# A change to a kernel

A Trainium2 kernel in raw Bass. Each change is traced through the code before it is run; then its result is given, and at the end why.

## The inputs

From the reference program:

~~~python
D_MODEL = 2048
BATCH = 1
SEQ = 256
DEPTH = 1
DEC_BATCH = 8
DEC_SEQ = 1
PAST_LEN = 2048
PAGE_SIZE = 128
D_MIX = D_MODEL
D_HGRN = D_MIX // 2
HGRN_DK = 128
HGRN_DV = 128
HGRN_HEADS = D_HGRN // HGRN_DV
D_FORGET = HGRN_HEADS * HGRN_DK
D_POOL = D_MIX - D_HGRN
POOL_WINDOWS = (2, 4, 8, 16)
N_POOL = len(POOL_WINDOWS)
D_PG = D_POOL // N_POOL
POOL_BUF = max(POOL_WINDOWS) - 1
D_IN = 2 * D_FORGET + 2 * D_HGRN + D_POOL
D_FF = -(-(8 * D_MODEL) // (3 * 256)) * 256
PLE_DIM = 256
CHUNK = 16
EPS = 1e-6
kernel_name = "hymba_hgrn2_multiscale_pool_decoder"
_drawn_inputs = setup_inputs
def setup_inputs(seed: int = 0) -> dict:
    key = jax.random.key(seed)
    ks = jax.random.split(key, 20)
    f32 = jnp.float32
    def nrm(k, shape, scale):
        return jax.random.normal(k, shape, f32) * scale
    def gain(k, shape):
        return 1.0 + 0.02 * jax.random.normal(k, shape, f32)
    return {
        'x_prompt': nrm(ks[0], (BATCH, SEQ, D_MODEL), 1.0),
        'x_sample': nrm(ks[1], (DEC_BATCH, DEC_SEQ, D_MODEL), 1.0),
        'state_hgrn': nrm(ks[2], (DEPTH, DEC_BATCH, HGRN_HEADS, HGRN_DK, HGRN_DV), 0.5),
        'state_pool': nrm(ks[3], (DEPTH, DEC_BATCH, POOL_BUF, D_POOL), 1.0),
        'p_prompt': nrm(ks[4], (DEPTH, BATCH, SEQ, PLE_DIM), 1.0),
        'p_sample': nrm(ks[5], (DEPTH, DEC_BATCH, DEC_SEQ, PLE_DIM), 1.0),
        'g_mix': gain(ks[6], (DEPTH, D_MODEL)),
        'w_in': nrm(ks[7], (DEPTH, D_MODEL, D_IN), D_MODEL ** -0.5),
        'lb_logits': nrm(ks[8], (DEPTH, D_FORGET), 0.5),
        'g_head': gain(ks[9], (DEPTH, HGRN_DV)),
        'w_pool': nrm(ks[10], (DEPTH, N_POOL, D_PG, D_PG), D_PG ** -0.5),
        'pool_scale': gain(ks[11], (DEPTH, D_POOL)),
        'w_out': nrm(ks[12], (DEPTH, D_MIX, D_MODEL), D_MIX ** -0.5),
        'g_ffn': gain(ks[13], (DEPTH, D_MODEL)),
        'w_gate_up': nrm(ks[14], (DEPTH, D_MODEL, 2 * D_FF), D_MODEL ** -0.5),
        'w_down': nrm(ks[15], (DEPTH, D_FF, D_MODEL), D_FF ** -0.5),
        'w_ple': nrm(ks[16], (DEPTH, PLE_DIM, D_MODEL), PLE_DIM ** -0.5),
        'g_ple': gain(ks[17], (DEPTH, D_MODEL)),
        'w_ple_gate': nrm(ks[18], (DEPTH, D_MODEL, D_MODEL), D_MODEL ** -0.5),
        'g_final': gain(ks[19], (D_MODEL,)),
    }
def setup_inputs(seed=0):
    import zlib
    import numpy as np
    out = dict(_drawn_inputs(seed))
    spreads = {}
    factors = {'g_head': 7.106, 'pool_scale': 5.444, 'g_ffn': 4.746, 'g_ple': 7.438, 'g_final': 2.91}
    for name, (base, spread) in spreads.items():
        noise = np.random.default_rng([zlib.crc32(name.encode()), seed]).standard_normal(out[name].shape)
        drawn = base * np.exp(spread * noise) if base else spread * noise
        out[name] = __import__('jax').numpy.asarray(drawn.astype(out[name].dtype))
    for name, factor in factors.items():
        out[name] = (out[name] * factor).astype(out[name].dtype)
    return out
~~~

## The kernel

This version passes the check below. Parts that the changes do not touch are left out, as marked.

~~~python
from contextlib import ExitStack
import numpy as np
import concourse.bass as bass
from concourse import mybir
ALU = mybir.AluOpType
ACT = mybir.ActivationFunctionType
F32 = mybir.dt.float32
F16 = mybir.dt.float16
U8 = mybir.dt.uint8
P = 128
D = 2048
KT = D // P
SEQ = 256
NSAMP = 8
TOK = SEQ + NSAMP
HEADS = 8
DK = 128
PAIRS = HEADS // 2
QUADS = HEADS // 4
# ... lines 20 to 23 left out
FT = DFF // P
EPS = 1e-6
LEVELS = 8
COLS = 512
BLOCK_KT = 2
TPG = COLS // P
RAW_SLOTS = 4
HL_SLOTS = 8
AHEAD = 4
# ... lines 33 to 43 left out
VEC_AT = {}
# ... lines 45 to 47 left out
class Stage:
    def __init__(self, prev, groups, bpg, closed=False, vstep=None, after_pad=0, dmas=1,
                 narrow=False, by_block=False, tpg=TPG):
        self.dmas, self.narrow = dmas, narrow
        self.groups, self.bpg, self.closed, self.after_pad = groups, bpg, closed, after_pad
# ... lines 53 to 66 left out
    def block(self, i, j):
        return i * self.bpg + (self.b0 + j)
    def raw_slot(self, j):
        return (self.v0 + j) % RAW_SLOTS
    def hl_slot(self, j, half=0):
        return (self.v0 + half * self.vstep + j) % HL_SLOTS
# ... lines 73 to 103 left out
S_FFN = Stage(S_FFN0, DFF // 256 - 1, 8, by_block=True)
S_DOWN = Stage(S_FFN, D // 256, FT // 4, vstep=FT // 4 + 1, by_block=True, tpg=2)
S_GATE = Stage(S_DOWN, 4, 8, after_pad=1, narrow=True)
# ... lines 107 to 111 left out
IN_HALF = (0, 0, 0, 1, 1, 1, 0, 1, 0, 1)
IN_GATED = (0, 1, 3, 4, 6, 7)
# ... lines 114 to 124 left out
VEC_K, EXP_K = 8, 10
FFN_SPLITS = (6, 9, 12)
# ... lines 127 to 135 stand in the diff
EARLY_SPLITS = (2, 4, 6, 8, 10, 12, 14)
X_SCALED = 4
# ... lines 138 to 144 left out
JOBS = [("xs", "dve"), ("xq", "dve"), ("vec", "dve")]
# ... lines 146 to 191 left out
JOB = {name: n for n, (name, _) in enumerate(JOBS)}
JOB_BANKS = 4
# ... lines 194 to 198 left out
def drain_of(name):
    return JOBS[JOB[name]][1], drained_value(JOB[name])
def build(nc, io):
    with ExitStack() as ctx:
        def sb(name, shape, dt=F32):
            return ctx.enter_context(nc.sbuf_tensor(name, shape, dt))
# ... lines 205 to 212 stand in the diff
        big = sb("big", [P, 6 * HEADS * TOK])
        hid = sb("hid", [P, KT * TOK])
        n_hi = nrm[:, 0:KT * TOK // 2].bitcast(F16).rearrange("p (k t) -> p k t", t=TOK)
        n_lo = nrm[:, KT * TOK // 2:].bitcast(F16).rearrange("p (k t) -> p k t", t=TOK)
# ... lines 217 to 231 left out
        FFW = FT * TOK // 2
        ff_hi = big[:, 0:FFW].bitcast(F16).rearrange("p (k t) -> p k t", t=TOK)
        ff_lo = big[:, FFW:2 * FFW].bitcast(F16).rearrange("p (k t) -> p k t", t=TOK)
# ... lines 235 to 240 left out
        spare = xe[:, KT * TOK:]
# ... lines 242 to 256 left out
        win = [xe[:, 2048 + 544 * n:2592 + 544 * n].rearrange("p (h t) -> p h t", h=2) for n in range(2)]
        u_last = xe[0:POOL_BUF + NSAMP, 3136:4160]
# ... lines 259 to 280 stand in the diff
        masks = sb("masks", [P, MASKS], U8)
        rcnt = sb("rcnt", [P, 4, 16])
        win_sel = sb("win_sel", [NSAMP * POOL_BUF, 4, NSAMP])
        vec = sb("vec", [P, NVEC])
        gm8 = sb("gm8", [P, KT])
# ... lines 286 to 306 stand in the diff
        xs_sq = mix[:, 0:KT * NSAMP].rearrange("p (k b) -> p k b", b=NSAMP)
        xs_n = mix[:, KT * NSAMP:2 * KT * NSAMP].rearrange("p (k b) -> p k b", b=NSAMP)
        xs_ssq = mix[:, 2 * KT * NSAMP:2 * KT * NSAMP + NSAMP]
        idle16 = hi[:, HL_SLOTS - 1, 0:TOK]
        acc = ctx.enter_context(nc.psum_tensor("acc", [P, TPG, 512], F32))
        wrk = ctx.enter_context(nc.psum_tensor("wrk", [P, JOB_BANKS, 512], F32))
# ... lines 313 to 326 left out
        hi_done, lo_done, used = sem("hi_done"), sem("lo_done"), sem("used")
        acc_done, acc_free = sem("acc_done"), sem("acc_free")
        gate_ready = sem("gate_ready")
        job_done = sem("job_done")
# ... lines 331 to 339 left out
        sq_ready, mean_ready, rstd_ready, xn_ready = sem("sq_ready"), sem("mean_ready"), sem("rstd_ready"), sem("xn_ready")
# ... lines 341 to 343 left out
        sf_out = sem("sf_out")
# ... lines 345 to 349 left out
        e_rstd, e_ready, osq_ready, kv4_ready, xn_bc, rs_final = sem("e_rstd"), sem("e_ready"), sem("osq_ready"), sem("kv4_ready"), sem("xn_bc"), sem("rs_final")
# ... lines 351 to 354 left out
        t_ready, sum_ready, p1_ready, up_chain, ff_hi_ready = (
            sem(n) for n in ("t_ready", "sum_ready", "p1_ready", "up_chain", "ff_hi_ready"))
        down_sums, down_p1, h_ready, nh_ready = (sem(n) for n in ("down_sums", "down_p1", "h_ready", "nh_ready"))
# ... lines 358 to 376 left out
        block = ctx.enter_context(nc.Block())
# ... lines 378 to 447 left out
        def _(pool):
# ... lines 449 to 451 left out
            for name, n in VEC_ROWS:
                at = VEC_AT[name][0]
# ... lines 454 to 505 left out
        def _(act):
            def split(st, i, j, half=0):
                act.wait_ge(landed[st.raw_slot(j)], 16 * st.landed(i, j))
                b = st.block(i, j)
                if not (isinstance(b, int) and b < HL_SLOTS):
                    act.wait_ge(used, b - st.hl_before(i, j) + 1)
                nc.scalar.activation(hi[:, st.hl_slot(j, half), :], raw[:, st.raw_slot(j), :], ACT.Copy,
                                     scale=WSCALE).then_inc(hi_done, 1)
# ... lines 514 to 525 left out
            def group(st, i, evac, nxt=None, between=None, done=AHEAD, late=0):
                for j in range(done, st.bpg):
                    split(st, i, j)
                    if between and j == AHEAD + 1:
                        between()
                if nxt is None:
                    for j in range(AHEAD - late):
                        split(st, i + 1, j)
                else:
                    for j in range(min(AHEAD, nxt.bpg)):
                        split(nxt, 0, j)
                evac()
                for j in range(AHEAD - late, AHEAD):
                    split(st, i + 1, j)
# ... lines 540 to 606 left out
            def quad_part(c, r):
# ... lines 608 to 623 left out
                elif r in (20, 21):
# ... lines 625 to 629 left out
                    for h in range(2):
                        for a in range(2):
                            nc.scalar.activation((a32, tg32)[h][:, a, 0:P], o_ps[:, h, a, :], ACT.Square,
                                                 accum_out=ss_o[:, 2 * p + h, a:a + 1])
                    nc.scalar.activation(o_tok[:, 2 * p:2 * p + 2], o_ps, ACT.Copy).then_inc(drained["act"], 1)
                elif r == 22:
# ... lines 636 to 645 stand in the diff
                    wait_job(f"kv_{p}")
                    if p:
                        wait_job(f"ou_{p - 1}_3")
                    nc.scalar.activation(kv_smp, wrk[:, JOB[f"kv_{p}"] % JOB_BANKS, :].bitcast(F16)
# ... lines 650 to 667 left out
            def square_h(i):
                for n in range(TPG):
                    act.wait_ge(acc_free, S_OUT_P[i].tile(0, n) + 1)
                    act.wait_ge(out_chain, i * TPG + (n + 1))
                    nc.scalar.activation(gate_t[:, n, :], h_all[:, i * TPG + n, :], ACT.Square).then_inc(hsq_ready, 1)
            for b in range(MIX_END):
# ... lines 674 to 692 left out
                if b == PD_HI_AT:
                    act.wait_ge(pool_ready, len(WINDOWS))
                    act.wait_ge(pd_ready, 1)
# ... lines 696 to 705 stand in the diff
            act.wait_ge(acc_free, S_PLE.t0)
            act.wait_ge(buf_stored, 16 * 3)
            for j in range(4):
# ... lines 709 to 714 left out
                if j == 0:
                    act.wait_ge(mean_ready, 4)
                    nc.scalar.activation(rs[:], rs[:], ACT.Sqrt).then_inc(rstd_ready, 1)
# ... lines 718 to 746 left out
            def next_high(i):
                act.wait_ge(h_ready, i + 1)
                at = bass.ds(i * 2, 2)
                nc.scalar.activation(n_hi[:, at, :], h_all[:, at, :], ACT.Copy, scale=HSCALE).then_inc(nh_ready, 1)
            def down_group(i, half, nxt, first=False):
                for j in range(4, S_DOWN.bpg):
# ... lines 753 to 755 left out
                    if first and j == 5:
                        act.wait_ge(mean_ready, 5)
                        nc.scalar.activation(rstd_bc, rstd_bc, ACT.Sqrt).then_inc(rstd_ready, 1)
# ... lines 759 to 765 left out
                if not first:
                    act.wait_ge(used, S_DOWN.block(i, S_DOWN.bpg - 1) + (1 if nxt is S_DOWN else 0))
                    nc.scalar.activation(comb[:, 0:HALF_T], banks[half].p1, ACT.Copy).then_inc(down_p1, 1)
            down_group(0, 0, S_DOWN, first=True)
            down_group(1, 1, S_DOWN)
            with act.Fori(1, S_DOWN.groups // 2 - 1) as i:
                down_group(i * 2, 0, S_DOWN)
# ... lines 773 to 779 stand in the diff
            last = S_GATE.groups - 1
            def y_taken(c):
                nc.scalar.activation(y_tok[:, 1, y_cols(c)], y_bank(act, f"yp_{c}_1")[:, 0:len(Y_GROUPS[c]) * P], ACT.Copy)\
                    .then_inc(drained["act"], 1)
            def late_sigmoid(n, cols, value):
                act.wait_ge(tail_acc, value)
                src = acc[:, late_bank(n, cols), cols]
                nc.scalar.activation(gate_t[:, n, cols], src, ACT.Sigmoid, scale=C_H).then_inc(tail_sig, 1)
# ... lines 788 to 798 left out
            act.wait_ge(mean_ready, 6)
            nc.scalar.activation(rs[:, 1:3], rs[:, 1:3], ACT.Sqrt).then_inc(rstd_ready, 1)
# ... lines 801 to 814 left out
        def _(dve):
            links = [0]
            stt, ts, tt = nc.vector.scalar_tensor_tensor, nc.vector.tensor_scalar, nc.vector.tensor_tensor
            def link(ins):
                if isinstance(ins, str):
                    dve.wait_ge(drained["dve"], drain_of(ins)[1])
                    return
                links[0] += 1
                ins.then_inc(chain, 1)
                dve.wait_ge(chain, links[0])
            def split(st, i, j, half=0):
                dve.wait_ge(hi_done, st.block(i, j) + 1)
                stt(lo[:, st.hl_slot(j, half), :], raw[:, st.raw_slot(j), :], WSCALE, hi[:, st.hl_slot(j, half), :],
                    ALU.mult, ALU.subtract).then_inc(lo_done, 1)
            def group(st, i, evac, nxt=None, between=None, done=AHEAD, late=0):
                later = [(st, i, j) for j in range(done, st.bpg)]
                later += [(st, i + 1, j) for j in range(AHEAD - late)] if nxt is None else \
                    [(nxt, 0, j) for j in range(min(AHEAD, nxt.bpg))]
                for n, s in enumerate(later):
                    split(*s)
                    if between:
                        between(n)
                evac()
                for j in range(AHEAD - late, AHEAD):
                    split(st, i + 1, j)
            def wait_job(name):
                dve.wait_ge(job_done, job_value(name))
            def newton(r, v, tmp):
                link(stt(tmp, r, -0.5, r, ALU.mult, ALU.mult))
                link(tt(tmp, tmp, v, ALU.mult))
                return stt(r, tmp, 1.5, r, ALU.add, ALU.mult)
# ... lines 846 to 856 left out
            def drain(ins, name):
                ins.then_inc(drained["dve"], 1)
                return name
            def bank(name):
                return wrk[:, JOB[name] % JOB_BANKS, :]
# ... lines 862 to 887 left out
            def v(name):
                at, n = VEC_AT[name]
# ... lines 890 to 908 left out
            tt(n_lo[:, :, SEQ:TOK], xs_n, n_hi[:, :, SEQ:TOK], ALU.subtract).then_inc(ns_ready, 1)
            for k in range(KT):
# ... lines 911 to 917 left out
                drain(stt(n_lo[:, k, 0:SEQ], bank(f"n1_{k}")[:, 0:SEQ], gm8[:, k:k + 1], n_hi[:, k, 0:SEQ],
                          ALU.mult, ALU.subtract), f"n1_{k}")
            def constants():
                dve.wait_ge(rstd_ready, 2)
# ... lines 922 to 924 left out
                for l in range(LEVELS - 2):
                    for a in range(2):
                        at, n = P + 2 * (P - (P >> l)) + a * (64 >> l), 64 >> l
# ... lines 928 to 930 left out
                link(last)
                nc.vector.tensor_copy(masks[:, P:], masks_f[:, P:]).then_inc(masks_ready, 1)
                link(nc.vector.reciprocal(lbt[:, 2, :], lbt[:, 1, :]))
# ... lines 934 to 940 stand in the diff
                    link(ts(pt_hi[:, k, :], bank(f"pt_{k}")[:, 0:TOK], NSCALE, None, ALU.mult))
                    drain(stt(pt_lo[:, k, :], bank(f"pt_{k}")[:, 0:TOK], NSCALE, pt_hi[:, k, :],
                              ALU.mult, ALU.subtract), f"pt_{k}")
# ... lines 944 to 947 left out
            def evict_in(i):
                if i not in IN_GATED:
                    return
                gate0, at = IN_GATED.index(i) * TPG, TPG * IN_HALF[i]
                for n in range(TPG):
# ... lines 953 to 963 left out
                    else:
                        stt(sg_all[:, k, :], acc[:, n, 0:TOK], C_N, gate_t[:, n, :], ALU.mult, ALU.mult).then_inc(acc_free, 1)
            def halves(x, l):
                return x.rearrange("p h (n s k) -> p h n s k", s=2, k=1 << l)
            def level(c, l):
# ... lines 969 to 978 left out
                for x, first in ((q, 1), (k, 0)):
                    for a in range(2):
                        at, own, other = slice(a * n, (a + 1) * n), first ^ a, 1 - (first ^ a)
# ... lines 982 to 1021 left out
            def take_scores(c, l):
# ... lines 1023 to 1031 left out
                for a in range(2):
                    at = P + 2 * (P - (P >> l)) + a * n
# ... lines 1034 to 1126 left out
            for b in range(MIX_END):
# ... lines 1128 to 1156 left out
                if b == BUF_AT:
                    wait_job("sb")
                    drain(nc.vector.tensor_copy(sb_sum[:].rearrange("p k b -> p (k b)"), bank("sb")[:, 0:64]), "sb")
                if b == U_LAST_AT[1]:
                    sample_windows()
                if b in WINDOW_AT:
# ... lines 1163 to 1180 stand in the diff
                if b in O_NORM_AT:
                    h = 2 * O_NORM_AT.index(b)
# ... lines 1183 to 1186 left out
                if b - 1 in O_MIX_AT:
                    wait_job(f"sf_{QUADS - 1}")
# ... lines 1189 to 1197 stand in the diff
                if b in range(X_TURN_AT, X_TURN_AT + KT // 2):
                    ks = slice(2 * (b - X_TURN_AT), 2 * (b - X_TURN_AT) + 2)
# ... lines 1200 to 1211 left out
            ts(diag_smp, ident[0:NSAMP, 0:NSAMP], rs[0:NSAMP, 2:3], None, ALU.mult).then_inc(diag_ready, 1)
# ... lines 1213 to 1258 left out
            def ff_low(i):
                dve.wait_ge(ff_hi_ready, i + 1)
                at = bass.ds(i * 2, 2)
                tt(ff_lo[:, at, :], a32[:], ff_hi[:, at, :], ALU.subtract).then_inc(ff_ready, 1)
# ... lines 1263 to 1277 left out
            def token_sums_down(f, cs, n):
                c, m = cs[n], len(cs)
                if f >= 2:
                    base = 4 + (0 if cs is T_SOON else 4 * len(T_SOON))
                    dve.wait_ge(t_ready, base + (0 if f == 2 else 2 * m) + n + 1)
                a, b = DOWN_T[c]
# ... lines 1284 to 1299 stand in the diff
                weight_sums(s_sum[u], S_FFN.hl_slot(4 + 2 * u), f, sum_ready, i * (3 * NPAIRS) + 3 * FAST_PAIRS.index(u))
            def down_sum(i, half, u, f):
# ... lines 1302 to 1309 stand in the diff
                dve.wait_ge(esum_ready, i * 2 + 1)
                tt(e_ssq, e_ssq, e_sq, ALU.add).then_inc(esum_ready, 1)
# ... lines 1312 to 1325 left out
            split(S_FFN, 0, AHEAD - 1)
            for f in range(2, 4):
                token_sums_ffn(f)
            for n in range(2):
                dve.wait_ge(state_out[n], 16 * PAIRS)
            def ffn_group(i, nxt, i_nxt, between=None):
                def sums(u, f):
                    if u in FAST_PAIRS:
                        up_sums(i, u, f)
                split(S_FFN, i, 4)
# ... lines 1336 to 1365 left out
            def next_low(i):
                dve.wait_ge(nh_ready, i + 1)
                at = bass.ds(i * 2, 2)
                stt(n_lo[:, at, :], h_all[:, at, :], HSCALE, n_hi[:, at, :], ALU.mult, ALU.subtract).then_inc(n_ready, 2)
            def scale_e(i):
                e = e_all[:, bass.ds(i * 2, 2), :]
                tt(e, e, rstd_bc.unsqueeze(1).to_broadcast([P, 2, TOK]), ALU.mult).then_inc(e_ready, 2)
# ... lines 1373 to 1406 left out
            def down_first():
# ... lines 1408 to 1413 left out
                for f in range(2):
                    for n in range(len(T_LATE)):
                        token_sums_down(f, T_LATE, n)
                split(S_DOWN, 0, 10)
                split(S_DOWN, 1, 0, 1)
                for f in range(2, 4):
# ... lines 1420 to 1426 stand in the diff
                def sums(u, fs=range(3)):
                    for f in fs:
                        down_sum(i, half, u, f)
                def ahead(j):
                    if nxt:
# ... lines 1432 to 1456 stand in the diff
            with dve.Fori(1, S_DOWN.groups // 2 - 1) as i:
                down_group(i * 2, 0)
                down_group(i * 2 + 1, 1)
            down_group(S_DOWN.groups - 2, 0)
            down_group(S_DOWN.groups - 1, 1, nxt=S_GATE)
            last_evac()
            def gate_tile(i, n, summed=True):
# ... lines 1464 to 1467 left out
                dve.wait_ge(acc_free, S_GATE.tile(i, n) + 1)
                tt(h, h, tg32[:, 0, :], ALU.add).then_inc(gate_chain, 1)
                dve.wait_ge(gate_chain, (i * TPG + n) * 3 + 1)
                tt(h_sq, h, h, ALU.mult).then_inc(gate_chain, 1)
                if summed:
# ... lines 1473 to 1478 stand in the diff
            g_ple = vec[:, at:at + n]
            gf = VEC_AT["g_final"][0]
            g_fin = vec[:, gf:gf + KT]
            def gained(i, ns=range(TPG)):
                for n in ns:
# ... lines 1484 to 1493 stand in the diff
                drain(nc.vector.tensor_copy(y_tok[:, 0, y_cols(c)], y_bank(dve, f"yp_{c}_0")[:, 0:n]), f"yp_{c}_0")
            def late_tile(n, cols, sig, at, summed):
                dve.wait_ge(tail_sig, sig)
                h, t, sq = tile_of(h_all, last_gate, n)[:, cols], tg32[:, 0, cols], h_sq[:, cols]
                stt(t, gate_t[:, n, cols], one(g_ple, last_gate, n), tile_of(e_all, last_gate, n)[:, cols],
                    ALU.mult, ALU.mult).then_inc(tail_chain, 1)
                dve.wait_ge(tail_chain, at + 1)
                tt(h, h, t, ALU.add).then_inc(tail_chain, 1)
                dve.wait_ge(tail_chain, at + 2)
                tt(sq, h, h, ALU.mult).then_inc(tail_chain, 1)
                if summed:
                    dve.wait_ge(tail_chain, at + 3)
                    tt(h_ssq[:, cols], h_ssq[:, cols], sq, ALU.add).then_inc(tail_chain, 1)
            def late_gain(n, toks):
                h = tile_of(h_all, last_gate, n)[:, toks]
                ts(h, h, one(g_fin, last_gate, n), None, ALU.mult).then_inc(hg_part, 1)
            def late_rstd(name, at, n, cols, value):
                v, r = ss[:, cols], rs[:, cols]
                wait_job(name)
                link(drain(ts(v, bank(name)[:, 0:n], 1.0 / D, EPS, ALU.mult, ALU.add), name))
                nc.vector.reciprocal(r, v).then_inc(mean_ready, 1)
                dve.wait_ge(rstd_ready, at)
                newton(r, v, rt[:, 0:n]).then_inc(rs_final, 1)
                dve.wait_ge(rs_final, value)
            def scaled(a, cols):
                ts(y_tok[:, a, cols], y_tok[:, a, cols], rs[:, a:a + 1], None, ALU.mult).then_inc(y_scaled, 1)
# ... lines 1520 to 1526 stand in the diff
            gained(last_gate, (0,))
            y_taken(1)
            gate_tile(last_gate, 1)
            gained(last_gate, (1,))
            y_taken(2)
            dve.wait_ge(gate_chain, (last_gate * TPG + 2) * 3)
# ... lines 1533 to 1536 left out
            tt(smp_sums.rearrange("p (b k) -> p b k", k=KT), both[0], both[1], ALU.add).then_inc(tail_chain, 1)
# ... lines 1538 to 1540 left out
            tt(h_smp.rearrange("p (b k) -> p b k", k=KT), h_all[:, :, SEQ:TOK].rearrange("p k b -> p b k"),
               g_fin.unsqueeze(1).to_broadcast([P, NSAMP, KT]), ALU.mult).then_inc(hg_part, 1)
# ... lines 1543 to 1555 left out
        def _(pe):
# ... lines 1557 to 1570 left out
            def stream(st, i, x_hi, x_lo, ready=None, layout=None, sigmoid_frees=False, woven=None, blocks=None):
                for j in range(blocks or st.bpg):
# ... lines 1573 to 1580 left out
                    for n in (j // 2,) if narrow else range(TPG):
# ... lines 1582 to 1590 left out
                        for kk in range(8 if narrow else BLOCK_KT):
                            at, kt = layout(j, n, kk) if layout else (kk * COLS + n * P, BLOCK_KT * j + kk)
                            if narrow:
                                at, kt = kk * P, 8 * (j % 2) + kk
# ... lines 1595 to 1682 left out
            def sample_kv(p):
                pe.wait_ge(kv4_ready, p // 2 + 1)
                out = job(f"kv_{p}").bitcast(F16)
                for n in range(8):
                    at = 16 * (p % 2) + 4 * (n % 4)
# ... lines 1688 to 1794 left out
            def sample_jobs(p, r):
# ... lines 1796 to 1800 left out
                elif r == 10:
# ... lines 1802 to 1809 left out
                    last.then_inc(job_done, 1)
                    yield
            def buffer_sums():
# ... lines 1813 to 1815 left out
                for k in range(8):
                    last = mm(out[:, k * NSAMP:(k + 1) * NSAMP], buf_tok[:, k * P:(k + 1) * P], win_sel[:, k // 2, :],
                              start=True, stop=True)
                    if k == 7:
                        last.then_inc(job_done, 1)
                    yield
            def last_u(n):
                pe.wait_ge(acc_free, (9 + n) * TPG)
                out = job(f"ut_{n}")
                for k in range(4):
                    last = nc.tensor.transpose(out[0:POOL_BUF + NSAMP, k * P:(k + 1) * P],
                                               u_all[:, 4 * n + k, SEQ - POOL_BUF:TOK], ident[:])
                    if k == 3:
                        last.then_inc(job_done, 1)
                    yield
# ... lines 1831 to 1837 stand in the diff
                pe.wait_ge(xn_o, 4 * (j + 1))
                for n in range(4):
                    last = nc.tensor.transpose(out[:, n * P:(n + 1) * P], o_tok[:, 2 * j + n // 2, n % 2, :],
                                               backwards(ident[:]) if n % 2 else ident[:])
                    if n == 3:
                        last.then_inc(job_done, 1)
# ... lines 1844 to 1877 left out
            def token_sums(name, summed, value):
# ... lines 1879 to 1883 left out
                last.then_inc(job_done, 1)
            def sum_h(j):
                if j == 1:
                    token_sums("hs", out_chain, TPG + KT)
                if j == 2:
# ... lines 1889 to 1891 left out
                    mm(out[:, SEQ:TOK], ones[0:NSAMP, :], diag_smp, start=True, stop=True).then_inc(job_done, 1)
            stream(S_PLE, 0, pt_hi, pt_lo, ready=sum_h, layout=lambda j, n, kk: (kk * COLS + n * P, kk))
            def ffn_ready(j):
                pe.wait_ge(n_ready, j + 1)
                pe.wait_ge(n_odd, j + 1)
# ... lines 1897 to 1912 stand in the diff
                    for a in range(2):
                        mm(out, left(0, a), right(1, a), start=begin and a == 0 and out is b.p1, stop=False,
                           skip_group_check=True)
                        last = mm(out, left(1, a), right(0, a), start=False, stop=end and a == 1, skip_group_check=True)
                return last
            def ffn_block(i, j):
                pe.wait_ge(lo_done, S_FFN.block(i, j) + 1)
                slot, up, jj = S_FFN.hl_slot(j), j // 4, j % 4
                fast = up and j // 2 - 2 in FAST_PAIRS
                for m in range(2):
# ... lines 1923 to 1927 left out
                    for kk in range(4):
                        at, kt = kk * 256 + m * P, 4 * jj + kk
# ... lines 1930 to 1948 left out
            mm(out[:, 0:TOK], ones[:], e_ssq, start=True, stop=True).then_inc(job_done, 1)
# ... lines 1950 to 1952 left out
            def down_block(i, half, j, plain, final=False):
                pe.wait_ge(lo_done, S_DOWN.block(i, j) + 1)
# ... lines 1955 to 1958 left out
                slot, b = S_DOWN.hl_slot(j, half), last_banks if final else banks[half]
                fast = not plain and any(j - a in (0, 1) for a in DOWN_PAIRS)
                end = j == S_DOWN.bpg - 1
                for m in range(2):
                    out = (b.a, b.b)[m][:, 0:TOK]
                    for kk in range(4):
                        at, kt = kk * 256 + m * P, 4 * j + kk
                        wh, wl = hi[:, slot, at:at + P], lo[:, slot, at:at + P]
                        mm(out, wh, ff_hi[:, kt, :], start=j == 0 and kk == 0, stop=False, skip_group_check=True)
                        if not fast:
                            mm(out, wh, ff_lo[:, kt, :], start=False, stop=False, skip_group_check=True)
                            last = mm(out, wl, ff_hi[:, kt, :], start=False, stop=end and kk == 3, skip_group_check=True)
                    if final and end and m == 0:
                        last.then_inc(half_done, 1)
# ... lines 1973 to 1981 stand in the diff
            def down_group(i, half, plain=False, final=False):
                for j in range(S_DOWN.bpg):
                    down_block(i, half, j, plain, final)
# ... lines 1985 to 1991 left out
            def y_transposes(c):
                ks = Y_GROUPS[c]
                pe.wait_ge(hg_ready, ks[-1] + 1)
                for a in range(2):
                    out = job(f"yp_{c}_{a}")
                    for n, k in enumerate(ks):
                        last = nc.tensor.transpose(out[:, n * P:(n + 1) * P], h_all[:, k, a * P:(a + 1) * P], ident[:])
                        if k == ks[-1]:
                            last.then_inc(job_done, 1)
                        yield
            stream(S_GATE, 0, n_hi, n_lo, ready=lambda j: pe.wait_ge(n_ready, KT // 2 + 2 * j + 2))
            with pe.Fori(1, S_GATE.groups - 1) as i:
                stream(S_GATE, i, n_hi, n_lo, sigmoid_frees=True)
            last_gate = S_GATE.groups - 1
            stream(S_GATE, last_gate, n_hi, n_lo, sigmoid_frees=True, blocks=2 * LATE_TILES[0],
                   woven=lambda j: y_transposes(Y_AT.index(j)) if j in Y_AT else iter(()))
            def late_pass(n, cols, small):
                out = acc[:, late_bank(n, cols), cols]
                pe.wait_ge(gate_ready, SIG_GATE + last_gate * TPG + (n + 1 - TPG if cols is LATE_COLS else n - 1))
                for j in (2 * n, 2 * n + 1):
                    pe.wait_ge(lo_done, S_GATE.block(last_gate, j) + 1)
                    for kk in range(8):
                        kt, slot = 8 * (j % 2) + kk, S_GATE.hl_slot(j)
# ... lines 2015 to 2048 left out
            sums, turns = job("yb"), job("yp_3_0")
# ... lines 2050 to 2089 left out
def kernel(**inputs):
# ... lines 2091 to 2093 left out
    arrays, io = {}, {}
    given = {n: np.ascontiguousarray(inputs[n]) for n in _INS} | _constants()
    for name, a in given.items():
        arrays[f"in_{name}_dram"] = a
        io[name] = nc.dram_tensor(f"in_{name}_dram", a.shape, mybir.dt.from_np(a.dtype), kind="ExternalInput").ap()
    for name, shape in _OUTS:
        io[name] = nc.dram_tensor(f"out_{name}_dram", shape, F32, kind="ExternalOutput").ap()
# ... lines 2101 to 2103 left out
~~~

## The check

Each version is built for the chip and then run in the instruction-level simulator with its race detector on. The run must end, and the outputs must be finite and agree with the reference within bounds. A version can fail by a data race, a semaphore race, a deadlock, NaN or inf, wrong values, a read of memory that it has not written, or a refusal by the build. The simulator fills memory that was never written with NaN and refuses most reads of bytes that still belong to an earlier tile. The race detector takes semaphore waits and drains, with what follows from them, as order. Queue order serves between TensorE's matmuls and transposes, except in the row-tile case below; on another engine it does not order a compute instruction's write after an earlier compute instruction's read, whatever the distance. It also counts as data races, when nothing orders them, two engines on one PSUM bank and 32-partition quadrant, reads included; two matmuls from different row tiles of one tiling mode into one bank and quadrant; and two Pool instructions in which different Q7 cores both read or both write the same 16 partitions, the cores being counted from each operand's start partition. A wait on an engine's compute instruction covers its earlier compute instructions. Most reads of SBUF or PSUM bytes last written under another tensor's name are refused, padding included.

## Change 1, to the kernel above

~~~diff
--- before.py
+++ after.py
@@ -127,9 +127,9 @@
 HALF_T = TOK // 2
 FAST_PAIRS = (0, 1)
 NPAIRS = len(FAST_PAIRS)
-DOWN_PAIRS = (2, 4, 6, 8)
-DOWN_T = ((0, 8), (8, 10), (10, 12), (12, 13), (13, 14), (14, 15), (15, 16))
-T_SOON, T_LATE = (1, 3), (0, 2, 4, 5, 6)
+DOWN_PAIRS = (0, 2, 4, 6, 8)
+DOWN_T = ((0, 8), (8, 10), (10, 12), (12, 14), (14, 15), (15, 16), (16, 17), (17, 18), (18, 19), (19, 20))
+T_SOON, T_LATE = (1, 3, 6, 7, 8), (0, 2, 4, 5, 9)
 DOWN_SUMS = 3 * len(DOWN_PAIRS)
 IDLE_MMS = (37, 9, 2, 10, 6, 3)
 HALF_D = D // 2
@@ -205,8 +205,8 @@
         def sem(name):
             return ctx.enter_context(nc.semaphore(name))
         raw = sb("raw", [P, RAW_SLOTS, BLOCK_KT * COLS])
-        hl = sb("hl", [P, 2, HL_SLOTS * BLOCK_KT * COLS], F16)
-        hi, lo = (hl[:, n, :].rearrange("p (s c) -> p s c", s=HL_SLOTS) for n in range(2))
+        hl = sb("hl", [P, HL_SLOTS, 2, BLOCK_KT * COLS], F16)
+        hi, lo = (hl[:, :, n, :] for n in range(2))
         nrm = sb("nrm", [P, KT * TOK])
         mix = sb("mix", [P, KT * TOK])
         xe = sb("xe", [P, 3 * D])
@@ -259,22 +259,20 @@
         kv_wide = [xe[:, n:n + 1024].bitcast(F16).rearrange("p (s c r) -> p s c r", s=2, r=32) for n in (3136, 1024)]
         sb_sum = sb("sb_sum", [P, 8, NSAMP])
         state = sb("state", [P, 2, NSAMP, P])
-        s16 = sb("s16", [P, 2, NSAMP, P], F16)
+        s16_all = sb("s16_all", [P, 8 * TOK], F16)
+        s16 = s16_all[:, 0:2 * NSAMP * P].rearrange("p (a b v) -> p a b v", a=2, b=NSAMP)
         t16 = mix[:, :].bitcast(F16).rearrange("p (h f q t) -> p h f q t", h=2, f=4, t=HALF_T)
         s_hi = (s16[:, 0], xe[:, 512:1024].bitcast(F16).rearrange("p (b v) -> p b v", b=NSAMP))
         s_lo = (s16[:, 1], mix[:, 3584:4096].bitcast(F16).rearrange("p (b v) -> p b v", b=NSAMP))
         q16 = sb("q16", [P, HEADS, NSAMP, 2], F16)
-        s_final = sb("s_final", [P, 4, P])
+        sf_all = sb("sf_all", [P, 2 * TOK])
+        s_final = sf_all[:, 0:4 * P].rearrange("p (h v) -> p h v", h=4)
         o_tok = sb("o_tok", [P, HEADS, 2, P])
-        s_sum = [x.bitcast(F16).rearrange("p (f h q c) -> p f h q c", f=4, h=2, c=P)
+        s_sum = [x.bitcast(F16).rearrange("p (f n c) -> p f n c", f=4, c=P)
                  for x in (state[:].rearrange("p h b v -> p (h b v)"), o_tok[:].rearrange("p h a v -> p (h a v)"))]
         gate_t = sb("gate_t", [P, TPG, TOK])
         a32 = sb("a32", [P, 2, TOK])
         tg32 = sb("tg32", [P, 2, TOK])
-        dt16 = [x.bitcast(F16) for x in (mix[:, :], big[:, 2 * FFW:2 * FFW + 4 * TOK], spare[:, 660:660 + 4 * TOK])]
-        dt16 += [s16[:].rearrange("p a b v -> p (a b v)")[:, 0:4 * TOK]]
-        dt16 += [x.rearrange("p a t -> p (a t)").bitcast(F16) for x in (a32[:], tg32[:], gate_t[:, 0:2])]
-        dt16 = [x.rearrange("p (h f q t) -> p h f q t", h=2, f=4, t=HALF_T) for x in dt16]
         ident = sb("ident", [P, P])
         ones = sb("ones", [P, P])
         ident16 = sb("ident16", [P, P], F16)
@@ -286,21 +284,25 @@
         gf8 = sb("gf8", [P, KT])
         gh8 = sb("gh8", [P, 1])
         ps8 = sb("ps8", [P, 8])
-        lbt = sb("lbt", [P, 4, 8])
-        nomlb = sb("nomlb", [P, 8])
+        mixed = sb("mixed", [P, TOK])
+        at = [0, 64, 128, 192, 208, 224, 256, 264]
+        o_smp, o_sq, o_ms, ss_o, rs_o, lbt, nomlb = (mixed[:, a:b] for a, b in zip(at, at[1:]))
+        o_smp, o_sq, o_ms = (x.rearrange("p (h b) -> p h b", b=NSAMP) for x in (o_smp, o_sq, o_ms))
+        ss_o, rs_o = (x.rearrange("p (h a) -> p h a", a=2) for x in (ss_o, rs_o))
+        lbt = lbt.rearrange("p (n k) -> p n k", k=8)
         ss = sb("ss", [P, 3])
         rs = sb("rs", [P, 3])
         rt = sb("rt", [P, HEADS * 2])
-        ss_o = sb("ss_o", [P, HEADS, 2])
-        rs_o = sb("rs_o", [P, HEADS, 2])
-        o_smp = sb("o_smp", [P, HEADS, NSAMP])
-        o_sq = sb("o_sq", [P, HEADS, NSAMP])
-        o_ms = sb("o_ms", [P, HEADS, NSAMP])
-        pt_hi = sb("pt_hi", [P, 2, TOK], F16)
-        pt_lo = sb("pt_lo", [P, 2, TOK], F16)
+        pt_all = sb("pt_all", [P, 4 * TOK], F16)
+        pt_hi, pt_lo = (pt_all[:, 2 * n * TOK:2 * (n + 1) * TOK].rearrange("p (k t) -> p k t", t=TOK) for n in range(2))
+        dt16 = [x.bitcast(F16) for x in (mix[:, :], big[:, 2 * FFW:2 * FFW + 4 * TOK], spare[:, 660:660 + 4 * TOK])]
+        dt16 += [s16_all[:]]
+        dt16 += [x.rearrange("p a t -> p (a t)").bitcast(F16) for x in (a32[:], tg32[:], gate_t[:, 2:4])]
+        dt16 += [sf_all[:].bitcast(F16), pt_all[:], gate_t[:, 0:2].rearrange("p a t -> p (a t)").bitcast(F16)]
+        dt16 = [x.rearrange("p (h f q t) -> p h f q t", h=2, f=4, t=HALF_T) for x in dt16]
         h_sq, h_ssq = a32[:, 0, :], a32[:, 1, :]
         k_pack = a32[:].rearrange("p a t -> p (a t)")[:, 0:4 * P].rearrange("p (h t) -> p h t", h=4)
-        rstd_bc, smp_sums = gate_t[:, TPG - 1, :], gate_t[:, 0, 0:P]
+        rstd_bc, smp_sums = mixed[:], gate_t[:, 0, 0:P]
         diag, diag_smp = tg32[:, 0, 0:SEQ], tg32[0:NSAMP, 1, 0:NSAMP]
         ss10, rs10, nt10 = (gate_t[:, n, 0:2 + NSAMP] for n in range(3))
         sq_act, sq_dve = gate_t[:, 3, 0:2], gate_t[:, 3, 8:10]
@@ -636,10 +638,10 @@
                     wait_job(f"sf_{c}")
                     if c:
                         act.wait_ge(sf_out, 16 * c)
-                    nc.scalar.activation(s_final[:], wrk[:, JOB[f"sf_{c}"] % JOB_BANKS, :]
+                    nc.scalar.activation(s_final, wrk[:, JOB[f"sf_{c}"] % JOB_BANKS, :]
                                          .rearrange("p (h v) -> p h v", h=4), ACT.Copy).then_inc(drained["act"], 1)
                     act.wait_ge(drained["act"], drain_of(f"sf_{c}")[1])
-                    act.dma_start(io["new_hgrn_prompt"][0, 0, 4 * c:4 * c + 4].rearrange("h d v -> d h v"), s_final[:])\
+                    act.dma_start(io["new_hgrn_prompt"][0, 0, 4 * c:4 * c + 4].rearrange("h d v -> d h v"), s_final)\
                         .then_inc(sf_out, 16)
             def sample_part(p, r):
                 if r == 0:
@@ -696,10 +698,10 @@
                     nc.scalar.activation(pd_hi, pd_all, ACT.Copy, scale=NSCALE).then_inc(pd_hi_ready, 1)
                 if b == ROOT_AT:
                     act.wait_ge(mean_ready, 2)
-                    nc.scalar.activation(rs_o[:], rs_o[:], ACT.Sqrt).then_inc(rstd_ready, 1)
+                    nc.scalar.activation(rs_o, rs_o, ACT.Sqrt).then_inc(rstd_ready, 1)
                 if b == SAMPLE_ROOT_AT:
                     act.wait_ge(mean_ready, 3)
-                    nc.scalar.activation(o_sq[:], o_sq[:], ACT.Sqrt).then_inc(rstd_ready, 1)
+                    nc.scalar.activation(o_sq, o_sq, ACT.Sqrt).then_inc(rstd_ready, 1)
                 if b in O_MIX_AT:
                     mix_high(O_MIX_AT.index(b))
             square_h(OUT_GROUPS - 1)
@@ -773,7 +775,6 @@
                 down_group(i * 2 + 1, 1, S_DOWN)
             down_group(S_DOWN.groups - 2, 0, S_DOWN)
             down_group(S_DOWN.groups - 1, 1, S_GATE)
-            act.wait_ge(e_ready, KT)
             group(S_GATE, 0, lambda: gates(S_GATE, 0, range(TPG), C_H), between=lambda: next_high(S_DOWN.groups - 1))
             with act.Fori(1, S_GATE.groups - 1) as i:
                 group(S_GATE, i, lambda: gates(S_GATE, i, range(TPG), C_H, reuse=True))
@@ -934,7 +935,7 @@
                 link(tt(lbt[:, 2, :], lbt[:, 1, :], lbt[:, 2, :], ALU.mult))
                 link(tt(lbt[:, 0, :], lbt[:, 2, :], lbt[:, 2, :], ALU.subtract))
                 link(ts(lbt[:, 3, :], lbt[:, 0, :], -1.0, 1.0, ALU.mult, ALU.add))
-                link(ts(nomlb[:], lbt[:, 3, :], -1.0, None, ALU.mult))
+                link(ts(nomlb, lbt[:, 3, :], -1.0, None, ALU.mult))
             def ple_tokens():
                 for k in range(2):
                     wait_job(f"pt_{k}")
@@ -1163,18 +1164,18 @@
                     window(WINDOW_AT.index(b))
                 if b == RMS_AT:
                     dve.wait_ge(drained["act"], drain_of(f"o_{PAIRS - 1}")[1])
-                    link(ts(ss_o[:], ss_o[:], 1.0 / P, EPS, ALU.mult, ALU.add))
-                    nc.vector.reciprocal(rs_o[:], ss_o[:]).then_inc(mean_ready, 1)
+                    link(ts(ss_o, ss_o, 1.0 / P, EPS, ALU.mult, ALU.add))
+                    nc.vector.reciprocal(rs_o, ss_o).then_inc(mean_ready, 1)
                 if b == ROOT_AT + 1:
                     dve.wait_ge(rstd_ready, 3)
-                    link(newton(rs_o[:], ss_o[:], rt[:].rearrange("p (h a) -> p h a", a=2)))
+                    link(newton(rs_o, ss_o, rt[:].rearrange("p (h a) -> p h a", a=2)))
                 if b == SAMPLE_AT[-1] + 10:
                     dve.wait_ge(drained["dve"], drain_of(f"os_{PAIRS - 1}")[1])
-                    tt(o_sq[:], o_smp[:], o_smp[:], ALU.mult).then_inc(osq_ready, 1)
+                    tt(o_sq, o_smp, o_smp, ALU.mult).then_inc(osq_ready, 1)
                 if b == SAMPLE_ROOT_AT + 1:
                     dve.wait_ge(rstd_ready, 4)
-                    link(newton(o_sq[:], o_ms[:], gate_t[:, 0, 0:HEADS * NSAMP].rearrange("p (h b) -> p h b", b=NSAMP)))
-                    link(tt(o_smp[:], o_smp[:], o_sq[:], ALU.mult))
+                    link(newton(o_sq, o_ms, gate_t[:, 0, 0:HEADS * NSAMP].rearrange("p (h b) -> p h b", b=NSAMP)))
+                    link(tt(o_smp, o_smp, o_sq, ALU.mult))
                 if b == PD_LO_AT:
                     dve.wait_ge(pd_hi_ready, 1)
                     stt(pd_lo, pd_all, NSCALE, pd_hi, ALU.mult, ALU.subtract).then_inc(pd_ready, 1)
@@ -1189,9 +1190,9 @@
                     mix_low(O_MIX_AT.index(b - 1), O_MIX_AT.index(b - 1) + 1)
                 if b == OSS_AT:
                     wait_job("oss")
-                    link(drain(ts(o_ms[:], bank("oss")[:, 0:64].rearrange("p (h b) -> p h b", b=NSAMP), 1.0 / P,
+                    link(drain(ts(o_ms, bank("oss")[:, 0:64].rearrange("p (h b) -> p h b", b=NSAMP), 1.0 / P,
                                   EPS * Q_UP * Q_UP, ALU.mult, ALU.add), "oss"))
-                    nc.vector.reciprocal(o_sq[:], o_ms[:]).then_inc(mean_ready, 1)
+                    nc.vector.reciprocal(o_sq, o_ms).then_inc(mean_ready, 1)
                 if b == SAMPLE_MIX_AT:
                     sample_mix(0)
                     sample_mix(1)
@@ -1284,16 +1285,14 @@
                 k0 = 4 * DOWN_PAIRS[0]
                 token_sums(dt16[c], ff_both[:, :, k0 + 2 * a:k0 + 2 * b, :], f)
             def weight_sums(s, s0, f, done, n):
-                w = hl[:, :, s0 * BLOCK_KT * COLS:(s0 + 2) * BLOCK_KT * COLS]\
-                    .rearrange("p h (q k m c) -> p h q k m c", k=2, m=2, c=P)
+                w = hl[:, s0:s0 + 2].rearrange("p s h c -> p (s h c)").rearrange("p (n k m c) -> p n k m c", k=2, m=2, c=P)
                 if f == 0:
-                    for k, x in enumerate((w[:, :, :, 1, 1], w[:, :, :, 0, 0])):
-                        last = tt(s[:, k], w[:, :, :, 0, 1], x, ALU.subtract)
-                    last.then_inc(done, 1)
+                    x, y = w[:, :, 0, 0], w[:, :, 0, 1].unsqueeze(1).to_broadcast([P, 2, 8, P])
+                    x = bass.AP(x.tensor, x.offset, [list(x.ap[0]), [3 * P, 2]] + [list(d) for d in x.ap[1:]])
+                    tt(s[:, 0:2], y, x, ALU.subtract).then_inc(done, 1)
                     return
                 dve.wait_ge(done, n + f)
-                x = w[:, :, :, 0, 0] if f == 1 else w[:, :, :, 1, 0]
-                tt(s[:, f + 1], x, s[:, 0 if f == 1 else 2], ALU.subtract).then_inc(done, 1)
+                tt(s[:, f + 1], w[:, :, f - 1, 0], s[:, f], ALU.subtract).then_inc(done, 1)
             def up_sums(i, u, f):
                 if f == 0:
                     dve.wait_ge(lo_done, S_FFN.block(i, 5 + 2 * u) + 1)
@@ -1302,8 +1301,8 @@
                 j = DOWN_PAIRS[u]
                 if f == 0:
                     dve.wait_ge(lo_done, S_DOWN.block(i, j + 1) + 1)
-                    dve.wait_ge(used, S_DOWN.block(i, j - 3 - (S_DOWN.bpg - 8 if u < 2 else 0)) + 1)
-                weight_sums(s_sum[u % 2], S_DOWN.hl_slot(j, half), f, down_sums, (i - 1) * DOWN_SUMS + 3 * u)
+                    dve.wait_ge(used, S_DOWN.block(i, j - 3 - (S_DOWN.bpg - 2 * len(DOWN_PAIRS) if u < 2 else 0)) + 1)
+                weight_sums(s_sum[(u + half) % 2], S_DOWN.hl_slot(j, half), f, down_sums, (i - 1) * DOWN_SUMS + 3 * u)
             def square_e(i):
                 e = tile_of(e_all, i, 0) if isinstance(i, int) else e_all[:, bass.ds(i, 1)].rearrange("p a t -> p (a t)")
                 tt(e_sq, e, e, ALU.mult).then_inc(esum_ready, 1)
@@ -1420,7 +1419,8 @@
                     for n in range(len(T_LATE)):
                         token_sums_down(f, T_LATE, n)
                 split(S_DOWN, 1, 1, 1)
-                scale_e(0)
+                for f in range(3):
+                    down_sum(1, 1, 0, f)
                 for j in range(2, AHEAD):
                     split(S_DOWN, 1, j, 1)
             def down_group(i, half, nxt=None, evac=None):
@@ -1432,25 +1432,28 @@
                         split(nxt, 0, j)
                     else:
                         split(S_DOWN, i + 1, j, 1 - half)
-                sums(0)
                 split(S_DOWN, i, 4, half)
+                sums(1)
                 if evac:
                     evac()
                 else:
                     down_evac(i - 1, 1 - half)
                 split(S_DOWN, i, 5, half)
-                sums(1)
-                for j in range(6, 9):
-                    split(S_DOWN, i, j, half)
-                sums(2, (0,))
+                sums(2)
+                split(S_DOWN, i, 6, half)
+                split(S_DOWN, i, 7, half)
+                sums(3)
+                split(S_DOWN, i, 8, half)
                 next_low(i - 1)
                 split(S_DOWN, i, 9, half)
-                sums(2, (1, 2))
+                sums(4)
                 split(S_DOWN, i, 10, half)
-                sums(3)
                 ahead(0)
-                scale_e(i)
-                for j in range(1, AHEAD):
+                ahead(1)
+                if not nxt:
+                    for f in range(3):
+                        down_sum(i + 1, 1 - half, 0, f)
+                for j in range(2, AHEAD):
                     ahead(j)
             down_first()
             down_group(1, 1, evac=first_evac)
@@ -1473,6 +1476,7 @@
                     dve.wait_ge(gate_chain, (i * TPG + n) * 3 + 2)
                     tt(h_ssq, h_ssq, h_sq, ALU.add).then_inc(gate_chain, 1)
             def evac_gate(i):
+                dve.wait_ge(e_ready, i * TPG + TPG)
                 for n in range(TPG):
                     gate_tile(i, n)
             at, n = VEC_AT["g_ple"]
@@ -1484,10 +1488,13 @@
                     dve.wait_ge(gate_chain, (i * TPG + n) * 3 + 2)
                     h = tile_of(h_all, i, n)[:, 0:SEQ]
                     ts(h, h, one(g_fin, i, n), None, ALU.mult).then_inc(hg_ready, 1)
-            group(S_GATE, 0, lambda: (dve.wait_ge(e_ready, KT), evac_gate(0)),
-                  between=lambda n: next_low(S_DOWN.groups - 1) if n == 1 else None)
+            def behind_split(i, n):
+                if n in (3, 4):
+                    scale_e(i * 2 + n - 3)
+            group(S_GATE, 0, lambda: evac_gate(0),
+                  between=lambda n: next_low(S_DOWN.groups - 1) if n == 1 else behind_split(0, n))
             with dve.Fori(1, S_GATE.groups - 1) as i:
-                group(S_GATE, i, lambda: evac_gate(i), between=lambda n: gained(i - 1) if n == 5 else None)
+                group(S_GATE, i, lambda: evac_gate(i), between=lambda n: gained(i - 1) if n == 5 else behind_split(i, n))
             last_gate = S_GATE.groups - 1
             def y_taken(c):
                 n = len(Y_GROUPS[c]) * P
@@ -1520,7 +1527,10 @@
             split(S_GATE, last_gate, 4)
             gained(last_gate - 1)
             split(S_GATE, last_gate, 5)
+            scale_e(2 * last_gate)
+            scale_e(2 * last_gate + 1)
             y_taken(0)
+            dve.wait_ge(e_ready, KT)
             gate_tile(last_gate, 0)
             split(S_GATE, last_gate, 6)
             split(S_GATE, last_gate, 7)
@@ -1831,7 +1841,7 @@
             def sample_sums():
                 out = job("oss")
                 pe.wait_ge(osq_ready, 1)
-                mm(out[:, 0:64], ones[:], o_sq[:].rearrange("p h b -> p (h b)"), start=True, stop=True).then_inc(job_done, 1)
+                mm(out[:, 0:64], ones[:], o_sq.rearrange("p h b -> p (h b)"), start=True, stop=True).then_inc(job_done, 1)
                 yield
             def o_features(j):
                 out = job(f"ot_{j}")
@@ -1897,16 +1907,16 @@
             stream(S_FFN0, 0, n_hi, n_lo, ready=ffn_ready)
             def corrections(b, slot, s, q, x_hi, x_lo, kt, t, begin, end, done, n):
                 def w(m, k):
-                    return lambda h, a: hl[:, h, slot * BLOCK_KT * COLS + (2 * a + k) * 256 + m * P:][:, 0:P]
+                    return lambda h, a: hl[:, slot, h, (2 * a + k) * 256 + m * P:][:, 0:P]
                 def ws(f):
-                    return lambda h, a: s[:, f, h, q + a, :]
+                    return lambda h, a: s[:, f, 2 * q + 2 * h + a, :]
                 def r(k, c):
                     return lambda h, a: (x_hi, x_lo)[h][:, kt + 2 * a + k, c * HALF_T:(c + 1) * HALF_T]
                 def rs_(f):
                     return lambda h, a: t(h, f, a)
                 for out, left, right, ready in ((b.p2, w(0, 1), r(1, 0), 0), (b.p4, w(1, 1), rs_(3), 0),
-                                                (b.p1, w(0, 0), r(0, 0), 0), (b.p5, ws(0), rs_(0), 1),
-                                                (b.p7, ws(1), rs_(1), 1), (b.p6, ws(2), rs_(2), 2),
+                                                (b.p1, w(0, 0), r(0, 0), 0), (b.p5, ws(1), rs_(0), 1),
+                                                (b.p7, ws(0), rs_(1), 1), (b.p6, ws(2), rs_(2), 2),
                                                 (b.p3, ws(3), r(1, 1), 3)):
                     if ready:
                         pe.wait_ge(done, n + ready)
@@ -1973,9 +1983,9 @@
                 if fast:
                     if j == DOWN_PAIRS[0]:
                         pe.wait_ge(t_ready, 4 + 4 * len(DOWN_T))
-                    u = j // 2 - DOWN_PAIRS[0] // 2
+                    u = (j - DOWN_PAIRS[0]) // 2
                     q = 2 * (j - DOWN_PAIRS[0])
-                    last = corrections(b, slot, s_sum[u % 2], 2 * (j % 2), ff_hi, ff_lo, 4 * j,
+                    last = corrections(b, slot, s_sum[(u + half) % 2], 2 * ((j - DOWN_PAIRS[0]) % 2), ff_hi, ff_lo, 4 * j,
                                        lambda h, f, a: t_piece(q + a)[:, h, f], j == DOWN_PAIRS[0], j == DOWN_PAIRS[-1] + 1,
                                        down_sums, (i - 1) * DOWN_SUMS + 3 * u)
                 last.then_inc(used, 1)
~~~

### Trace

1. The hunks in order.
 - Constants: `DOWN_PAIRS` gains 0; `DOWN_T` has 10 pieces; `T_SOON` and `T_LATE` have 5 each; `DOWN_SUMS` goes from 12 to 15.
 - `hl` becomes `[P, 8, 2, 1024]` F16.
 - `s16`, `s_final`, `pt_hi`/`pt_lo` become views of `s16_all`, `sf_all`, `pt_all`; `s_sum` gets layout `(f n c)`.
 - `o_smp`, `o_sq`, `o_ms`, `ss_o`, `rs_o`, `lbt`, `nomlb` become views of `mixed`; `rstd_bc` moves from `gate_t[:, 3]` to `mixed`. `dt16` has 10 entries.
 - ACT drops `act.wait_ge(e_ready, KT)`.
 - `weight_sums` is rewritten with a hand-built AP; `down_sum` changes its `used` wait and its buffer parity.
 - `down_first` and `down_group` are reordered; `scale_e` moves to the gate stage.
 - PE `corrections` and `down_block` get new indices.

2. Space. `s16_all` has 2112 F16 = 4224 B against 4096; `sf_all` 528 fp32 = 2112 B against 2048; `pt_all` 2112 B, as before. `mixed` is 1056 B and replaces 64+64+64+16+16+32+8 = 264 floats. Growth is 192 B.

3. `mixed` offsets: `at = [0,64,128,192,208,224,256,264]` gives seven slices of widths 64, 64, 64, 16, 16, 32, 8, in the order unpacked. `lbt` `(n k)` with k=8 is 4 by 8. The name `at` is rebound later before use. `o_sq.rearrange("p h b -> p (h b)")` merges contiguous dims. `ss_o[:, 2 * p + h, a:a + 1]` stays `[P,1]`.

4. The pieces: `dt16` indices 0 `mix`, 1 `big`, 2 `spare`, 3 `s16_all`, 4 `a32`, 5 `tg32`, 6 `gate_t[2:4]`, 7 `sf_all`, 8 `pt_all`, 9 `gate_t[0:2]`. A piece holds h2*f4*q*132 elements; 2112 F16 give q = 2112/1056 = 2. `mix` has 4224 fp32 = 8448 F16, so q = 8. `DOWN_T` widths are 8,2,2,2,1,1,1,1,1,1. Indices 1 and 2 take `4*TOK` fp32 = 2112 F16, so q = 2. Index 3 has q = 2, width 2. `a32` has 528 fp32 = 1056 F16, q = 1. `sf_all` 1056 F16, q = 1; `pt_all` declared `4*TOK` F16 = 1056, q = 1. `s16_all` declared `8*TOK` = 2112, q = 2, which fits. This corrects step 2: `s16_all` is 4224 B and `pt_all` 2112 B, both as stated there. Total q is 20 = 5 pairs * 4, matching `t_piece(q + a)` with q up to 2*9 = 18, plus 1.

5. T_SOON writes at 1, 3, 6, 7, 8: `big` tail, `s16_all`, `gate_t[2:4]`, `sf_all`, `pt_all`. Is `sf_all` still being read by the DMA out with `sf_out`? `token_sums_ffn` waits on `state_out`, but the `sf_out` wait stands in lines left out, if any. On the printed lines, `act.wait_ge(sf_out, 16 * c)` with c = 1 covers only the first quad's store; the second store (16 to 32) is read from `sf_all` while DVE later writes `dt16[7]`. In the old kernel `s_final` was not reused, so no wait for `sf_out` >= 32 was needed except at the kernel's end. Which lines could order it? Printed DVE waits before the T_SOON sums include `dve.wait_ge(state_out[n], 16 * PAIRS)`, covering the sample state, and `t_ready`, chained through DVE itself. `state_out` increments belong to other DMAs. The Trainium skill's page on DMA engines says completion is not FIFO per issuing engine, and `state_out`, raised by DMAs of another queue, would not cover this one. ACT's `buf_stored` 48 is also another transfer. The semaphore named `sf_out` stands at `sf_out = sem("sf_out")`, and the diff adds no wait on it.

6. Could an unseen line hold that wait? The diff adds none, and the passing code had no printed need: `sf_{c}` has c in 0, 1 with `QUADS` = 2. Lines 1189 (`wait_job(f"sf_{QUADS - 1}")`) concern `job_done`, not `sf_out`. A final `sf_out` wait would be natural at the end of an engine's program, which comes after the T_SOON writes. Is there a transitive path from the DMA's completion to DVE? It would need some engine to wait for `sf_out` >= 32 before the down stage; printed lines show only `16 * c`. Unprinted lines remain possible, since `xe` reuse waits on other stores.

7. `gate_t` and `rstd_bc`. Index 6 needs `gate_t[2:4]`, which held `rstd_bc`; that is now `mixed`, and `rstd_bc` is written while `mixed`'s old views are dead: `o_smp` was consumed by `sample_mix` on DVE, long before S_FFN. DVE's writers of `rstd_bc` are left out but use the name. `mixed` is fully written (264 floats) by the `rstd_bc` evacuation before the Sqrt.

8. `gate_t` in the gate stage: ACT `gates(S_GATE, 0, ...)` writes `gate_t` with sigmoid. Its overwriting of `dt16[6]` and `dt16[9]`, read by PE in the last down group, needs order: `gates` reads `acc` after `acc_done` for S_GATE group 0, which follows PE's down matmuls in queue order. The removed `act.wait_ge(e_ready, KT)` protected `rstd_bc` at `gate_t[3]`, which has moved, so that removal closes.

9. `weight_sums`. Per partition `hl[:, s0:s0+2]` flattens to 2*2*1024 = 4096, `(n k m c)` with n=8, k=2, m=2, c=128. n = 4s + 2h + q; `ws(f)` reads `2*q + 2*h + a` with q = 0 or 2, so 4s + 2h + a. It agrees. f=0: x starts at w(k0,m0), with an added dim step 3*128 = 384, that is (k1,m1). Output 0 is w01-w00 and output 1 is w01-w11. Old order: s0 = w01-w11, s1 = w01-w00; swapped, with `ws(1)` for p5 and `ws(0)` for p7. f=1: old s2 = w00 - s[0]; new `s[:, 2] = w00 - s[:, 1]`, same. f=2: old s3 = w10 - s2; new the same. The later dims step along one partition and stay inside the tensor: x is [P,2,8,128], last offset 384+7*512+127 = 4095.

10. Slot contiguity: `hl_slot` modulo 8 for even j with even base: pair slots s0, s0+1 must not wrap. `vstep = 12`, so half 1 shifts by 4; `S_DOWN.hl_slot(j)` parity was already even for j = 2.

11. `down_sum` waits. Five pairs, buffers alternate by `(u + half) % 2`; group half 0 ends with u=4 on buffer 0, then half 1 u=0 uses buffer 1. Reuse for u<2: j - 3 - (11-10) = -4 at u=0, so block i*11+b0-4, that is j=7 of the previous group, the last block of pair u=3, whose buffer was `(3+0)%2` = 1. This matches. u=1: j=2, gives -2, j=9 of the previous group, pair 4, buffer 0; matches `(1+1)%2`. u=2: j=4, gives 1, pair 0's end; matches. In `down_first`, `down_sum(1, 1, 0, f)` uses count (1-1)*15 = 0, and `split(S_DOWN, 1, 1, 1)` precedes it. Its `used` wait concerns group 0's j=7, which is plain; S_FFN's `s_sum[1]` reads are earlier still.

12. Deadlock check: `down_sum(i+1, 1-half, 0)` waits on group i's block 7, which needs sums(3), issued earlier. `sums(3)` waits on block j=3 `used`, needing pairs 0 and 1, issued earlier. `sums(4)` needs j=5, pair 2. No cycle is seen. `next_low` keeps its place.

13. `scale_e` in the gate stage: `behind_split` runs it for n=3,4 with tiles 2i..2i+1 pairs, giving `e_ready` 4 per group; `dve.wait_ge(e_ready, i * TPG + TPG)` matches, and the last group's two calls reach 16 = KT. `e_all` is read only by `gate_tile` afterwards, all on DVE; `square_e` finished before. `late_tile` follows the KT wait.

14. PE `t_ready` waits for 4 + 4*10 = 44; DVE makes 4 FFN counts, then 4*5 + 4*5. Base for T_LATE is 4 + 20, consistent. T_LATE indices 4, 5, 9 reuse `a32`, `tg32`, `gate_t[0:2]`, used by FFN evacuations that DVE also runs; index 8 `pt_all` was read by S_PLE matmuls, which precede PE work DVE has waited on.

15. Weighing. Layout, counts and parity close. The open item is `dt16[7]` over `sf_all` against the second `s_final` store; no printed line waits for 32 on `sf_out`, though long stretches of code are left out. Against that, the simulator needs a semaphore path, and one in an unprinted stretch (for instance in ACT's FFN part) cannot be excluded. A data race is the leading failure forecast; the riskiest access is the T_SOON write to `sf_all`.

Verdict before the run: it fails with a data race (chance of passing: 50 in 100).

### Result

The version failed with a data race.

~~~text
RaceCondition: Single-core race (core 0)
WRITE(sf_all) without proper synchronization with prior op READ(sf_all) that updates sf_out to 32, but this WRITE only waited on sf_out >= 16. The prior op is SDMA packets on HWDGE queue of Activation (qActDynamicHW) engines 0,1,2,3,4,5,6,7,8,9,10,11,12,13,14,15 (#3 on engine 0).
Prior Instruction I-1242 : ACT DMACopy wait:S[drained_act]>=20 out=[dt.float32@out_new_hgrn_prompt_dram_set+65536:[[128, 128], [16384, 4], [1, 128]]] in=[dt.float32@sf_all_set:[[528, 128], [128, 4], [1, 128]]] queue=qActDynamicHW mode=Copy oob_is_err=True cce_op=AluOpType.bypass single_packet=False ant_dge_precooked=True  update:S[sf_out]+=16
Current Instruction I-3709 : DVE TensorTensor out=[dt.float16@sf_all_set:[[1056, 128], [528, 2], [1, 132]]] in=[dt.float16@big_set+9108:[[25344, 128], [11616, 2], [1, 132]], dt.float16@big_set+8976:[[25344, 128], [11616, 2], [1, 132]]] op=AluOpType.subtract  update:S[t_ready]++1
~~~

## Trying a fix

Step 5 found this fault. In the message, the prior op is the second `sf_out` store (I-1242, `sf_out` to 32), reading `sf_all`; the current one is the DVE subtract of I-3709, whose write knows only 16. A repair can supply 32, that is `16 * QUADS`, on DVE beside the `state_out` waits.

~~~diff
--- before.py
+++ after.py
@@ -1328,4 +1328,5 @@
             for n in range(2):
                 dve.wait_ge(state_out[n], 16 * PAIRS)
+            dve.wait_ge(sf_out, 16 * QUADS)
             def ffn_group(i, nxt, i_nxt, between=None):
                 def sums(u, f):
~~~

Both stores of `s_final` together give `sf_out` 32, so the new wait completes only after the last of them has read `sf_all`, and it precedes every DVE write of `dt16[7]`. The stores are issued in the mix stage and depend on nothing in the FFN, so no cycle arises. No space or count changes. The remaining risk is a second race behind the first, at `gate_t[:, 2:4]`, `pt_all` or `mixed`, whose other accesses stand partly in left-out lines. Chance of passing: 77 in 100.

The patched version passed the check.

The run confirms that the wait for 32 orders both stores before DVE reuses `sf_all`, with no deadlock and no second fault in the check; it was not run on a chip. The patch cures the fault, since it waits for real completion. No part of change 1 is given up. The wait stands before the whole FFN loop, though only `dt16[7]` needs it. That it precedes every such write and closes no cycle rested partly on left-out lines, and the pass bears it out.

## Why change 1 failed

The rule that decides is the check's own: an engine's write over the source of a DMA that ACT issues needs a wait, its own or one that it follows through other semaphores, that covers that DMA's completion, and a wait for the earlier store's count does not. The Trainium skill's DMA page supports it, since only the full count means that a DMA is complete.

Before the change `s_final` was a tensor of its own. Only ACT's second copy rewrote it, behind `act.wait_ge(sf_out, 16 * c)`, so the second store had no later writer to fear.

On a chip a late store could send token sums to `new_hgrn_prompt`. The Trainium skill's architecture page calls unsynchronised access a real hazard; the long gap makes damage unlikely (not run).

The trace in hindsight. Step 5 decided it. Some side remarks are wrong, none of them deciding. Step 4 claims to correct step 2 but only repeats its numbers. Step 5 says that `token_sums_ffn` waits on `state_out`, but the printed wait stands after its calls. Step 6 gives line 1189 for a `wait_job` that stands at 1188. Step 13 says that only `gate_tile` reads `e_all` afterwards, but `late_tile` reads it too, behind the KT wait that the step then names. Recounted: q totals 20, `t_ready` 44, the farthest AP offset 4095, `e_ready` 16, and the `used` offsets -4, -2 and 1, all as written.

Step 6 left open a wait in unprinted code; the message closes that. Step 7's DVE writers of `rstd_bc` and step 14's FFN evacuations rested on left-out lines, as did step 11's plain group 0. The patched version passes with those lines unchanged, which settles these doubts for the check, not for a chip.

To carry over. When a change gives a DMA's source buffer a second use, count its completion semaphore up to the last DMA that reads the buffer, and look for a wait on that value before an engine's new write, on that engine or on another whose later signal it has waited for; a wait that served an earlier store does not cover the last one.
